# A change to a kernel

A Trainium2 kernel in raw Bass. Each change is traced through the code before it is run; then its result is given, and at the end why.

## The inputs

From the reference program:

~~~python
D_MODEL = 2048
BATCH = 1
SEQ = 256
DEPTH = 1
CHUNK = 64
Q_BLOCK = 128
N_MIXERS = 3
RMS_EPS = 1e-6
SB_HEADS = 16
SB_HEAD_DIM = D_MODEL // SB_HEADS
HG_HEADS = 16
HG_KEY_DIM = D_MODEL // HG_HEADS
HG_VAL_DIM = D_MODEL // HG_HEADS
HG_WIDTH = HG_HEADS * HG_KEY_DIM
MLA_HEADS = 16
MLA_NOPE = 128
MLA_ROPE = 64
MLA_V = 128
MLA_Q_RANK = 768
MLA_KV_RANK = 512
ROPE_THETA = 10000.0
D_FF = 4 * D_MODEL
MIX_WIDTH = D_MODEL
POOL_WIDTH = MIX_WIDTH // 2
POOL_WINDOWS = (2, 4, 8, 16)
POOL_GROUPS = len(POOL_WINDOWS)
POOL_GROUP_DIM = POOL_WIDTH // POOL_GROUPS
NSA_HEADS = 16
NSA_HEAD_DIM = (MIX_WIDTH - POOL_WIDTH) // NSA_HEADS
NSA_KV_GROUPS = 4
NSA_Q_PER_KV = NSA_HEADS // NSA_KV_GROUPS
KV_WIDTH = NSA_KV_GROUPS * NSA_HEAD_DIM
N_BRANCH = 3
CMP_BLOCK = 32
CMP_STRIDE = 16
CMP_HIDDEN = 256
SEL_BLOCK = 64
N_SEL = 8
WINDOW = 512
FORCE_SCORE = 1e4
IN_SPLITS = (POOL_WIDTH, NSA_HEADS * NSA_HEAD_DIM) + (KV_WIDTH,) * 6 + (NSA_HEADS * N_BRANCH,)
REL_BUCKETS = 32
def setup_inputs(seed=0):
    out = dict(first_inputs(seed))
    for name, value in second_inputs(seed + 1).items():
        if name != "x":
            out[name + "_2"] = value
    return out
def setup_inputs(seed=0):
    import zlib
    import numpy as np
    out = dict(_drawn_inputs(seed))
    spreads = {}
    factors = {'mix_norm_w_2': 2.977,
     'q_norm_w_2': 8.0,
     'k_norm_w_2': 8.0,
     'cmp_k_pos_2': 5.661,
     'cmp_k_b1_2': 35.467,
     'cmp_v_b1_2': 64.0,
     'pool_scale_2': 8.637,
     'ffn_norm_w_2': 16.879,
     'ple_norm_w_2': 64.0,
     'rel_bias_2': 2.975,
     'cmp_v_pos_2': 8.0}
    for name, (base, spread) in spreads.items():
        noise = np.random.default_rng([zlib.crc32(name.encode()), seed]).standard_normal(out[name].shape)
        drawn = base * np.exp(spread * noise) if base else spread * noise
        out[name] = __import__('jax').numpy.asarray(drawn.astype(out[name].dtype))
    for name, factor in factors.items():
        out[name] = (out[name] * factor).astype(out[name].dtype)
    return out
~~~

## The kernel

This version passes the check below. Parts that the changes do not touch are left out, as marked.

~~~python
from contextlib import ExitStack
import numpy as np
import concourse.bass as bass
from concourse import mybir
P = 128
F32 = mybir.dt.float32
U32 = mybir.dt.uint32
ALU = mybir.AluOpType
ACT = mybir.ActivationFunctionType
AX_X = mybir.AxisListType.X
S = 256
D = 2048
# ... lines 13 to 22 left out
G, R, DK = 4, 4, 64
# ... lines 24 to 28 left out
PH, NK, TOPK = 8, 128, 16
SLOTS = PH * TOPK
EG = 2
GROUPS = 4
# ... lines 33 to 55 left out
def host_constants():
# ... lines 57 to 62 left out
    neg = np.concatenate([strict, np.zeros((P, P), np.float32), strict], axis=1)
    iota = np.broadcast_to(np.arange(TOPK, dtype=np.float32), (P, TOPK))
    cst = np.concatenate([ident, tri, ones, flip, neg, iota], axis=1)
# ... lines 66 to 71 left out
    band = np.concatenate([band[:P], band[P:, :, P:]], axis=2)
# ... lines 73 to 84 left out
def build(nc, a, out, line_dram):
    with ExitStack() as ctx:
# ... lines 87 to 129 left out
        idx = gbc[:, 0:MT * SLOTS].bitcast(U32)
        gts = gbc[:, MT * SLOTS:2 * MT * SLOTS]
        idxc = place("idxc", GROUPS * EG, U32)[0]
        hcur = place("hcur", GROUPS * EG)[0]
        hgel = place("hgel", GROUPS * EG)[0]
        wcur = place("wcur", GROUPS * EG)[0]
# ... lines 136 to 205 left out
        ubuf = [[big[:, s * 2048:(s + 1) * 2048] for s in pair] for pair in ((0, 1), (2, 6), (3, 4), (5, 7))]
        vbuf = [[vrows[:, (g * 2 + b) * 2048:(g * 2 + b + 1) * 2048] for b in range(EG)] for g in range(GROUPS)]
        xn = tm
        diag = [[eacc[:, (g * EG + b) * P:(g * EG + b + 1) * P] for b in range(EG)] for g in range(GROUPS)]
# ... lines 210 to 276 left out
        diag_ready = [sem(f"diag_ready{g}") for g in range(GROUPS)]
        idx_copied = sem("idx_copied")
        u_landed = [sem(f"u_landed{g}") for g in range(GROUPS)]
        v_landed = [sem(f"v_landed{g}") for g in range(GROUPS)]
        dots_done = [sem(f"dots_done{g}") for g in range(GROUPS)]
        gelu_done = [sem(f"gelu_done{g}") for g in range(GROUPS)]
        v_done = [sem(f"v_done{g}") for g in range(GROUPS)]
# ... lines 284 to 298 left out
        def _(sp):
# ... lines 300 to 303 left out
            def job(j, w, n0, k0=0, width=512, d=0):
                rows = w.rearrange("(c p) n -> p c n", p=P)
                for q in range(4):
                    unit(j, q, v3(raw, q * 2048, 4, 512)[:, :, 0:width],
                         rows[:, k0 + 4 * q:k0 + 4 * q + 4, bass.ds(n0, width)], d=d)
# ... lines 309 to 322 left out
            for n in range(8):
# ... lines 324 to 327 left out
                if n == 2:
# ... lines 329 to 331 left out
                    for n4 in range(2):
                        sp.dma_start(Xp[n4], bass.AP(line_dram.tensor, n4 * 4 * 512, [[1, P], [512, 4], [1, TRI_W]])
                                     ).then_inc(xp_landed[n4], 16)
                if n == 4:
                    for n4 in range(2, 4):
                        wait_aux_evac(sp, X["flip"] + 3 * (n4 - 2) + 2)
                        sp.dma_start(Xp[n4 - 2], bass.AP(line_dram.tensor, n4 * 4 * 512, [[1, P], [512, 4], [1, TRI_W]])
# ... lines 339 to 362 left out
            for q in range(4):
                if q % 2 == 0:
                    sp.wait_ge(v_done[q // 2], MT * SLOTS // (GROUPS * EG) * EG + EG)
                unit(J_GATE, q, v3(raw, q * 2048, 4, 512), rows[:, 4 * q:4 * q + 4, 0:512])
            for g in range(2, GROUPS):
                sp.wait_ge(v_done[g], MT * SLOTS // (GROUPS * EG) * EG + EG)
# ... lines 369 to 378 left out
        def _(act):
# ... lines 380 to 647 left out
            def gelus(m, i, g):
                act.wait_ge(dots_done[g], EG * (m * per + 1) + i * EG)
                nc.scalar.activation(hgel[:, g * EG:(g + 1) * EG], hcur[:, g * EG:(g + 1) * EG], ACT.Gelu,
                                     scale=rstd[:, m:m + 1]).then_inc(gelu_done[g], 1)
            per = SLOTS // (GROUPS * EG)
            best_weights(0)
            for m in range(MT):
                if m == 0:
                    for i in range(per // 2):
                        for g in range(GROUPS):
                            gelus(0, i, g)
                            step = GROUPS * i + g
                            if step in (10, 18, 26):
                                best_weights((step - 2) // 8)
                with act.Fori((1 - m) * per // 2, per) as i:
                    for g in range(GROUPS):
# ... lines 664 to 682 left out
        def _(dve):
# ... lines 684 to 1110 left out
            def expert_numbers(m, hh):
                at_ = m * SLOTS + hh * SH
                V_.scalar_tensor_tensor(idx[:, at_:at_ + SH], i1, float(NK), i2, ALU.mult, ALU.add).then_inc(idx_ready, 1)
# ... lines 1114 to 1116 left out
            def expert_weights(m, hh):
# ... lines 1118 to 1120 left out
                at_ = m * SLOTS + hh * SH
# ... lines 1122 to 1184 left out
            per = SLOTS // (GROUPS * EG)
            def dots(m, i, g):
                dve.wait_ge(u_landed[g], 16 * EG * (m * per + 1) + i * (16 * EG))
                for b in range(EG):
                    V_.tensor_tensor_reduce(out=ubuf[g][b], in0=ubuf[g][b], in1=xn[:, m, :], scale=1.0,
                                            scalar=0.0, op0=ALU.mult, op1=ALU.add,
                                            accum_out=hcur[:, g * EG + b:g * EG + b + 1]).then_inc(dots_done[g], 1)
            def weights(m, i, g):
                dve.wait_ge(gelu_done[g], m * per + 1 + i)
                V_.tensor_tensor(wcur[:, g * EG:(g + 1) * EG], hgel[:, g * EG:(g + 1) * EG],
                                 gts[:, bass.ds(i * (GROUPS * EG) + (m * SLOTS + g * EG), EG)], ALU.mult
                                 ).then_inc(w_done, 1)
                dve.wait_ge(w_done, GROUPS * m * per + g + 1 + i * GROUPS)
                dve.wait_ge(v_done[g], EG * m * per + EG + i * EG)
                for b in range(EG):
                    V_.tensor_scalar(diag[g][b], ident, wcur[:, g * EG + b:g * EG + b + 1], None, ALU.mult
                                     ).then_inc(diag_ready[g], 1)
            for m in range(MT):
                if m == 0:
                    for i in range(per // 2):
                        for g in range(GROUPS):
# ... lines 1206 to 1208 left out
                            step = GROUPS * i + g
# ... lines 1210 to 1215 left out
                        weights(0, i, GROUPS - 1)
                with dve.Fori((1 - m) * per // 2, per) as i:
                    dots(m, i, 0)
                    for g in range(1, GROUPS):
                        dots(m, i, g)
                        weights(m, i, g - 1)
                    weights(m, i, GROUPS - 1)
                dve.wait_ge(v_done[GROUPS - 1], EG * (m + 1) * per + EG)
# ... lines 1224 to 1247 left out
        def _(pe):
# ... lines 1249 to 1634 left out
            def sum_rows(m, i, last=False):
                for g in range(GROUPS):
                    pe.wait_ge(v_landed[g], 16 * EG * (m * per + 1) + i * (16 * EG))
                    for b in range(EG):
                        pe.wait_ge(diag_ready[g], EG * m * per + b + 1 + i * EG)
                        for n in range(NT):
                            mm = nc.tensor.matmul(banks[4 * m + n][:, :], diag[g][b], vbuf[g][b][:, n * 512:n * 512 + 512],
                                                  start=False, stop=last and g == GROUPS - 1 and b == EG - 1)
                        mm.then_inc(v_done[g], 1)
            per = SLOTS // (GROUPS * EG)
            wait_aux_evac(pe, X["psc"] + 7)
            wait_acc_evac(pe, A_WQ + 2)
            wait_acc_evac(pe, A_WQ + 3)
            for m in range(MT):
                for n in range(NT):
                    nc.tensor.matmul(banks[4 * m + n][:, :], ident, xr[:, m, n * 512:n * 512 + 512], start=True, stop=False)
                with pe.Fori(0, per - 1) as i:
                    sum_rows(m, i)
                sum_rows(m, per - 1, last=True)
            pe.wait_ge(peer_added, 2)
            pe.wait_ge(ple_landed, 32)
            wait_aux_free(pe, X["pt"])
            turn(X["pt"], [((2 * c + m) * P, pin[:, m, c * P:(c + 1) * P]) for c in range(2) for m in range(MT)])
            turn_stream(X["norm4"], 0)
            for n in range(NT):
                rows_job(J_GATE + n, A_GATE + n)
                for m in range(MT):
                    k = X["pp"] + 2 * n + m
                    wait_aux_free(pe, k)
                    for c in range(2):
                        mm = nc.tensor.matmul(aux(k)[:, :], pT[:, c, m * P:(m + 1) * P], plew[:, c, n * 512:n * 512 + 512],
                                              start=c == 0, stop=c == 1)
                    mm.then_inc(aux_done, 1)
        @block.gpsimd
        def _(pool):
            nc.gpsimd.memset(idxc[:, :], 0).then_inc(split_done, 8)
            pool.wait_ge(qk_norm, 2)
            nc.gpsimd.memset(flat[:, :, :, NCMP:], 0.0).then_inc(pads_ready, 1)
            wait_aux_evac(pool, X["qt"] + 3)
            nc.gpsimd.memset(big[:, 3584:3840], 0.0).then_inc(pads_ready, 1)
            pool.wait_ge(parts_used, used(J_WQ + 3))
            per = SLOTS // (GROUPS * EG)
            for g in range(GROUPS):
                pool.sem_inc(v_done[g], EG)
            def take_experts(m, i, g):
                nc.gpsimd.tensor_copy(idxc[:, g * EG:(g + 1) * EG],
                                      idx[:, bass.ds(i * (GROUPS * EG) + (m * SLOTS + g * EG), EG)]
                                      ).then_inc(idx_copied, 1)
                pool.wait_ge(idx_copied, 1)
                pool.sem_clear(idx_copied)
            def rows_u(g):
                for b in range(EG):
                    nc.gpsimd.indirect_dma_start(
                        out=ubuf[g][b], out_offset=None, in_=a["peer_u"],
                        in_offset=bass.IndirectOffsetOnAxis(ap=idxc[:, g * EG + b:g * EG + b + 1], axis=0),
                    ).then_inc(u_landed[g], 16)
            def rows_v(g):
                for b in range(EG):
                    nc.gpsimd.indirect_dma_start(
                        out=vbuf[g][b], out_offset=None, in_=a["peer_v"],
                        in_offset=bass.IndirectOffsetOnAxis(ap=idxc[:, g * EG + b:g * EG + b + 1], axis=0),
                    ).then_inc(v_landed[g], 16)
            pool.wait_ge(idx_ready, 1)
            pool.wait_ge(scm_moved, 3)
            wait_aux_evac(pool, X["psc"] + 6)
            wait_aux_evac(pool, X["psc"] + 7)
            for g in range(GROUPS):
                take_experts(0, 0, g)
                rows_u(g)
                rows_v(g)
            def more_rows(m, i):
                for g in range(GROUPS):
                    pool.wait_ge(v_done[g], EG * m * per + EG + i * EG)
                    take_experts(m, i, g)
                    rows_u(g)
                    rows_v(g)
            with pool.Fori(1, per // 2) as i:
                more_rows(0, i)
            pool.wait_ge(idx_ready, 2)
            with pool.Fori(per // 2, per) as i:
                more_rows(0, i)
            pool.wait_ge(idx_ready, 3)
# ... lines 1717 to 1724 stand in the diff
            "cmp_k_b1": "cmp_k_b1_2", "cmp_k_w2": "cmp_k_w2_2", "cmp_v_pos": "cmp_v_pos_2", "cmp_v_w1": "cmp_v_w1_2",
            "cmp_v_b1": "cmp_v_b1_2", "cmp_v_w2": "cmp_v_w2_2", "pool_w": "pool_w_2", "pool_scale": "pool_scale_2",
            "w_out": "w_out_2", "ffn_norm_w": "ffn_norm_w_2", "peer_w_q": "peer_w_q_2",
            "peer_sub_keys": "peer_sub_keys_2", "peer_u": "peer_u_2", "peer_v": "peer_v_2",
            "ple_norm_w": "ple_norm_w_2", "ple_w_gate": "ple_w_gate_2", "ple_w_proj": "ple_w_proj_2"}
_WHOLE = {"final_norm": "final_norm", "rel_bias": "rel_bias_2"}
def kernel(**inputs):
    import concourse.bacc as bacc
    from concourse.bass_utils import run_bass_kernel_spmd
    nc = bacc.Bacc("TRN2", target_bir_lowering=False, num_devices=1)
    arrays, aps = {}, {}
    def give(name, x):
        x = np.ascontiguousarray(x)
        arrays[f"in_{name}"] = x
        aps[name] = nc.dram_tensor(f"in_{name}", x.shape, mybir.dt.from_np(x.dtype), kind="ExternalInput").ap()
    for name, given in _SQUEEZE.items():
        x = np.asarray(inputs[given])
        give(name, x.reshape(x.shape[2:] if name == "p" else x.shape[1:]))
    for name, given in _WHOLE.items():
        give(name, inputs[given])
    for name, x in host_constants().items():
        give(name, x)
    out = nc.dram_tensor("out", (S, D), F32, kind="ExternalOutput").ap()
    line_dram = nc.dram_tensor("line", (16, 512), F32, kind="Internal").ap()
    build(nc, aps, out, line_dram)
    r = run_bass_kernel_spmd(nc, [arrays], core_ids=[0])
    return r.results[0]["out"].reshape(1, S, D)
~~~

## The check

Each version is built for the chip and then run in the instruction-level simulator with its race detector on. The run must end, and the outputs must be finite and agree with the reference within bounds. A version can fail by a data race, a semaphore race, a deadlock, NaN or inf, wrong values, a read of memory that it has not written, or a refusal by the build. The simulator fills memory that was never written with NaN and refuses most reads of bytes that still belong to an earlier tile.

## Change 1, to the kernel above

~~~diff
--- before.py
+++ after.py
@@ -1717,8 +1717,15 @@
             with pool.Fori(0, per // 2) as i:
                 more_rows(1, i)
             pool.wait_ge(idx_ready, 4)
-            with pool.Fori(per // 2, per) as i:
+            with pool.Fori(per // 2, per - 1) as i:
                 more_rows(1, i)
+            for g in range(GROUPS):
+                pool.wait_ge(dots_done[g], EG * (2 * per - 1))
+                take_experts(1, per - 1, g)
+                rows_u(g)
+            for g in range(GROUPS):
+                pool.wait_ge(v_done[g], EG * 2 * per)
+                rows_v(g)
 _SQUEEZE = {"x": "x", "sb_w_qkv": "sb_w_qkv", "sb_w_o": "sb_w_o", "norm_mix": "norm_mix", "norm_mlp": "norm_mlp",
             "mlp_w1": "mlp_w1", "mlp_w2": "mlp_w2", "p": "p_2", "mix_norm_w": "mix_norm_w_2", "w_in": "w_in_2",
             "q_norm_w": "q_norm_w_2", "k_norm_w": "k_norm_w_2", "cmp_k_pos": "cmp_k_pos_2", "cmp_k_w1": "cmp_k_w1_2",
~~~

### Trace

1. The diff has one hunk, on the gpsimd queue. The last loop for m=1 shrinks from `Fori(per // 2, per)` to `Fori(per // 2, per - 1)`. Trip per-1 is unrolled into two loops: the first waits on `dots_done[g]`, calls `take_experts(1, per - 1, g)` and `rows_u(g)`; the second waits on `v_done[g]` and calls `rows_v(g)`. Touched: `idxc`, `ubuf`, `vbuf`, `idx_copied`, `u_landed`, `v_landed`.

2. Constants. SLOTS = 8*16 = 128, GROUPS*EG = 8, so per = 16. S = 256 gives MT = 2 with P = 128 (its line is left out; `m` covers two row blocks). The shortened loop runs i = 8..14; the new code covers i = 15. No trip is lost.

3. The new v_done threshold. The old wait at m=1, i=15 is EG*m*per + EG + i*EG = 32 + 2 + 30 = 64. The new one is EG*2*per = 64. v_done starts with EG = 2 from `pool.sem_inc`, then gains 1 per b, 2 per trip. Before global trip 31, 31 trips give 2 + 62 = 64. Equal, so `rows_v` still overwrites vbuf[g] only after the matmuls of trip 30.

4. The dots_done threshold: EG*(2*per - 1) = 62. dots_done gains 2 per trip from `dots`, no visible initial increment. The reader `gelus` waits EG*(m*per+1)+i*EG, which at m=0, i=0 is 2, so the base is zero. After trips 0..30 the count is 62. So the wait means both dots of trip 30 have finished, and those are the last reads and writes of ubuf[g] before trip 31. It cannot be met early, since trip 31 needs the new u rows.

5. What else did the old v_done wait cover for ubuf and idxc? ubuf is read and written only by `dots` in the printed lines; 62 closes that. idxc[g] columns are read by the indirect DMAs of trip 30, u and v. `take_experts(1, 15, g)` rewrites idxc[g]. Is the v DMA of trip 30 finished reading its offsets? Formerly v_done = 64 implied the matmuls of trip 30, which wait `v_landed[g]` for that trip, so both v gathers had completed. Now dots_done = 62 implies only `dve.wait_ge(u_landed[g], ...)`, the u gathers.

6. Does queue order close it? In `more_rows(1, 14)` the order is take, rows_u(g), rows_v(g), for g = 0..3; then comes pool.wait_ge(dots_done[g], 62), then the tensor_copy to idxc. rows_v of trip 30 was issued after rows_u on the same queue. u landing says nothing of v: the Trainium skill states that two DMAs through one engine are not ordered, and that the ordering available is the completion semaphore. With SWDGE the descriptors are generated by Q7 cores from the offsets, on the GpSimd itself, but the skill also says consecutive Pool instructions are no barrier between cores. So the order between v's read of idxc and the copy's write has no semaphore in the printed lines.

7. Could another semaphore chain order it? `take_experts` waits only for its own `idx_copied` after the copy. dots_done[g] at trip 30 comes from DVE; DVE before it ran `weights(1, 13, 3)` and earlier, which wait v_done up to 2*16+2+26 = 60 for trip 29's start, meaning trips through 28 finished. For g = 3, dots(14, 3) follows weights(14, 1), which waits v_done[1] of 62: trip 29. Nothing there reaches v_landed of trip 30. So the write to idxc[:, 2g:2g+2] lacks a completion order behind rows_v of trip 30 for every g.

8. Does the first pair in the new code have trouble by itself? In the new code rows_v reads idxc[g] after the copy's `idx_copied` wait, and no later write to idxc[g] occurs. That is sound.

9. Deadlock: Pool waits dots_done[0..3] = 62, needing u rows of trip 30, already issued, and DVE progress. DVE at trip 30 in `weights(14, g)` waits v_done of 62, fed by trip 29's matmuls, whose rows are issued. Then v_done = 64 needs diag_ready of trip 30, which is produced. DVE trip 31 `dots` for g=0 needs u[0], issued early. No cycle.

10. Tail consumers: SP waits v_done = 16*2+2 = 34 for g, unchanged, and DVE's EG*(m+1)*per+EG = 66 is reached after trip 31. idx_copied reuse: clear follows each wait on one queue, as before.

11. Ranking: only the idxc overwrite in step 5 lacks an order. The v gather of trip 30 may still be reading its offsets, and a race detector judging by completion reports it on any schedule. Values would probably be right otherwise. The forecast is a data race on `idxc`, with a pass remaining possible if offsets count as consumed at issue.

Verdict before the run: it fails with a data race (chance of passing: 36 in 100).

### Result

The version failed with a data race.

~~~text
RaceCondition: Single-core race (core 0)
WRITE(idxc_81) without proper synchronization with prior op READ(idxc_81) that updates v_landed0 to 976, but this WRITE only waited on v_landed0 >= 960.
Prior Instruction I-17831 :  PL DMACopy out=[dt.float32@vrows_52_set:[[16384, 128], [1, 2048]]] in=[dt.float32@in_peer_v_set:[[2048, 16384], [1, 2048]], dt.uint32@idxc_81_set:[[8, 128], [1, 1]], R[Pool_last_index_17829]] queue=qPoolDynamic mode=Copy oob_is_err=True cce_op=AluOpType.bypass single_packet=False ant_dge_precooked=False  update:S[v_landed0]+=16
Current Instruction I-17904 :  PL TensorCopy wait:S[dots_done0]>=62 out=[dt.uint32@idxc_81_set:[[8, 128], [1, 2]]] in=[dt.uint32@gbc_64_set+248:[[2048, 128], [1, 2]]]  update:S[idx_copied]++1
~~~

## Trying a fix

Steps 5 and 7 found it. I-17904 is the `take_experts(1, per - 1, 0)` copy after `dots_done0` >= 62; I-17831 is trip 30's first v gather, raising `v_landed0` from 960 to 976. The second brings 992, the count the copy must await.

~~~diff
--- before.py
+++ after.py
@@ -1722,4 +1722,5 @@
             for g in range(GROUPS):
                 pool.wait_ge(dots_done[g], EG * (2 * per - 1))
+                pool.wait_ge(v_landed[g], 16 * EG * (2 * per - 1))
                 take_experts(1, per - 1, g)
                 rows_u(g)
~~~

32 * 31 = 992 counts both v gathers of trip 30, so their reads of `idxc` end before the copy. They are already issued, so the wait adds no cycle; trip 31's increments come after it. `hcur` stays safe, since `weights(1, 14, g)` waits for its gelu before trip 31's dots. The v gathers still wait for `v_done` 64. A fault could remain in the early write of `ubuf`, whose aliases stand partly in left-out lines. Chance of passing: 90 in 100.

The patched version passed the check.

The run confirms that waiting for `v_landed[g]` of 992 orders the copy behind trip 30's v gathers, and that no second fault showed. It says nothing of a chip, since the patched version was not run on one. The patch cures the fault. The early u gathers still need not wait for trip 30's matmuls, but each group's give up their overlap with trip 30's v gathers of the same group. Separate offset columns for the last trip would keep that too.

## Why change 1 failed

The message shows that here the detector holds the gather's read of its offsets open, because its semaphore increment is not covered by a wait, either directly or through a chain of other waits. Before the change the `v_done` wait stood for trip 30's matmuls, which themselves wait for both v gathers. Whether a chip is harmed is unclear: the Trainium skill says that Q7 cores generate the descriptors and that consecutive Pool instructions are no barrier between cores. Not run on a chip.

The trace in hindsight. The forecast was right. Step 5 decided it by asking what else the wait for 64 had covered, and steps 6 and 7 found no other chain.

Step 5's "ubuf is read and written only by `dots`" is false: `rows_u` writes it, and the memset of `big[:, 3584:3840]` lies inside `ubuf[0][1]`. Step 10's "SP waits v_done = 16*2+2 = 34" is false: 2*128//8*2 + 2 = 66.

The result settles step 11's doubt: for the detector, offsets do not count as consumed at issue. Step 2 inferred MT = 2 from S and P, since its line is left out; the +248 in the message is 128 + 15*8, which fits `m` = 1 and per = 16 but does not depend on MT.

To carry over. When an early wait replaces a later one so that part of a trip can start sooner, list every buffer the old wait protected, including the small offset tile that earlier indirect gathers still read, and check that the new wait, or another wait before the tile is rewritten, proves that those gathers have landed.
